# A change to a kernel

A Trainium2 kernel in raw Bass. Each change is traced through the code before it is run; then its result is given, and at the end why.

## The inputs

From the reference program:

~~~python
D_MODEL = 2048
BATCH = 1
SEQ = 512
DEPTH = 1
CHUNK = 64
MEM_LEN = 256
H_A = 16
HKV_A = 2
G_A = H_A // HKV_A
HD_A = 64
WINDOW = 128
W_CH = WINDOW // CHUNK
H_B = 16
HD_B = 64
QBLK = 128
H_C = 4
HD_C = 256
NUM_BUCKETS = 32
MAX_DISTANCE = 128
A_Q = H_A * HD_A
A_KV = HKV_A * HD_A
B_W = H_B * HD_B
C_W = H_C * HD_C
N_BRANCH = 3
BRANCH_W = 1024
LN_EPS = 1e-5
SPLIT_SIZES = (A_Q, A_KV, A_KV, A_Q,
               B_W, B_W, B_W, H_B, B_W,
               C_W, C_W,
               N_BRANCH * D_MODEL)
N_IN = sum(SPLIT_SIZES)
kernel_name = "hybrid_swa_sink_fox_memxattn_deepnorm"
_drawn_inputs = setup_inputs
def setup_inputs(seed: int = 0) -> dict:
    key = jax.random.key(seed)
    ks = jax.random.split(key, 16)
    beta = (8.0 * DEPTH) ** -0.25
    f32 = jnp.float32
    x = jax.random.normal(ks[0], (BATCH, SEQ, D_MODEL), f32)
    mem = jax.random.normal(ks[1], (BATCH, MEM_LEN, D_MODEL), f32)
    ln_in_g = 1.0 + 0.02 * jax.random.normal(ks[2], (D_MODEL,), f32)
    ln_in_b = 0.02 * jax.random.normal(ks[3], (D_MODEL,), f32)
    rel_table = 0.5 * jax.random.normal(ks[4], (NUM_BUCKETS, H_A), f32)
    col_scale = jnp.concatenate([
        jnp.ones((A_Q + A_KV,), f32), jnp.full((A_KV,), beta, f32), jnp.ones((A_Q + 2 * B_W,), f32),
        jnp.full((B_W,), beta, f32), jnp.ones((H_B + B_W + 2 * C_W + N_BRANCH * D_MODEL,), f32)])
    w_in = jax.random.normal(ks[5], (DEPTH, D_MODEL, N_IN), f32) * (D_MODEL ** -0.5) * col_scale
    b_gate = 0.02 * jax.random.normal(ks[6], (DEPTH, N_BRANCH, D_MODEL), f32)
    b_forget = jnp.linspace(1.0, 6.0, H_B, dtype=f32)[None, :] + 0.1 * jax.random.normal(ks[7], (DEPTH, H_B), f32)
    sinks = 0.5 * jax.random.normal(ks[8], (DEPTH, H_A), f32)
    mkv_scale = jnp.concatenate([jnp.ones((C_W,), f32), jnp.full((C_W,), beta, f32)])
    w_mem_kv = jax.random.normal(ks[9], (DEPTH, D_MODEL, 2 * C_W), f32) * (D_MODEL ** -0.5) * mkv_scale
    w_branch = jax.random.normal(ks[10], (DEPTH, N_BRANCH, BRANCH_W, D_MODEL), f32) * (BRANCH_W ** -0.5) * beta
    w_out = jax.random.normal(ks[11], (DEPTH, D_MODEL, D_MODEL), f32) * (D_MODEL ** -0.5) * beta
    ln_g = 1.0 + 0.02 * jax.random.normal(ks[12], (DEPTH, D_MODEL), f32)
    ln_b = 0.02 * jax.random.normal(ks[13], (DEPTH, D_MODEL), f32)
    return {"x": x, "mem": mem, "ln_in_g": ln_in_g, "ln_in_b": ln_in_b, "rel_table": rel_table,
            "w_in": w_in, "b_gate": b_gate, "b_forget": b_forget, "sinks": sinks,
            "w_mem_kv": w_mem_kv, "w_branch": w_branch, "w_out": w_out, "ln_g": ln_g, "ln_b": ln_b}
def setup_inputs(seed=0):
    import zlib
    import numpy as np
    out = dict(_drawn_inputs(seed))
    spreads = {}
    factors = {'mem': 8.0,
     'ln_in_g': 2.772,
     'ln_in_b': 2.939,
     'rel_table': 8.0,
     'b_gate': 8.0,
     'b_forget': 147.072,
     'sinks': 200.0,
     'w_mem_kv': 8.0,
     'ln_g': 24.551,
     'ln_b': 23.453}
    for name, (base, spread) in spreads.items():
        noise = np.random.default_rng([zlib.crc32(name.encode()), seed]).standard_normal(out[name].shape)
        drawn = base * np.exp(spread * noise) if base else spread * noise
        out[name] = __import__('jax').numpy.asarray(drawn.astype(out[name].dtype))
    for name, factor in factors.items():
        out[name] = (out[name] * factor).astype(out[name].dtype)
    return out
~~~

## The kernel

This version passes the check below. Parts that the changes do not touch are left out, as marked.

~~~python
from contextlib import ExitStack
import concourse.bass as bass
from concourse import mybir
F32 = mybir.dt.float32
F32R = mybir.dt.float32r
BF16 = mybir.dt.bfloat16
ALU = mybir.AluOpType
ACT = mybir.ActivationFunctionType
AX = mybir.AxisListType
P = 128
D = 2048
SEQ = 512
MEM = 256
TT = SEQ // P
MT = MEM // P
KT = D // P
BW = 1024
BT = BW // P
HEADS = 16
PAIRS = HEADS // 2
HC = 4
WIN = 192
LN_EPS = 1e-5
ALPHA = 2.0 ** 0.25
NEG = -1e30
TOEP = 320
N_BRANCH = 3
AQ, AK, AV, AG = 0, 1024, 1152, 1280
BQ, BK, BV, BF, BG = 2304, 3328, 4352, 5376, 5392
CQ, CG, MG = 6416, 7440, 8464
RING = 4
LOOKAHEAD = 3
CW = 1024
CK = CW // P
OB = 512
ON = OB // 2
DVE_COLS = 1600
CH_K = 0
CH_C = CH_K + 8 * HC
CH_MC = CH_C + 8 * HC
CH_F = CH_MC + 3 * KT
CH_B = CH_F + 2
CH_MB = CH_B + 8 * PAIRS
CH_KV = CH_MB + 3 * KT
CH_A = CH_KV + 4
CH_MA = CH_A + 4 * PAIRS
CH_OUT = CH_MA + 3 * KT
OUT_CH = 16
CH_END = CH_OUT + OUT_CH * (D // (2 * OB))
JOB_K = 0
JOB_C = JOB_K + 4 * HC
JOB_MC = JOB_C + 4 * HC
JOB_F = JOB_MC + 2 * KT
JOB_B = JOB_F + 1
JOB_MB = JOB_B + 4 * PAIRS
JOB_KV = JOB_MB + 2 * KT
JOB_A = JOB_KV + 2
JOB_MA = JOB_A + 2 * PAIRS
FILL_K = 8
FILL_C = FILL_K + 6 * HC
FILL_B = FILL_C + 2 * HC
FILL_KV = FILL_B + 8 * PAIRS
FILL_A = FILL_KV + 2
class Steps:
    def __init__(self, eng, sem, per, i=0):
        self.eng, self.sem, self.per, self.i, self.n = eng, sem, per, i, 0
    def mark(self, ins):
        ins.then_inc(self.sem, 1)
        self.n += 1
    def settle(self):
        self.eng.wait_ge(self.sem, self.i * self.per + self.n)
    def close(self):
        assert self.n == self.per, (self.sem, self.n, self.per)
def q_off(qb):
    return P * (qb * (qb + 1) // 2)
def k_off(kb):
    return P * sum(TT - k for k in range(kb))
def program(nc, x, mem, ln_in_g, ln_in_b, rel_table, w_in, b_gate, b_forget, sinks,
# ... lines 79 to 83 left out
    h_dram = nc.dram_tensor("h_scratch", (TT, P, D), F32, kind="Internal").ap()
    toep = nc.dram_tensor("toeplitz_scratch", (HEADS, P, TOEP), F32, kind="Internal")
    cum_dram = nc.dram_tensor("cumlog_scratch", (HEADS, 3, SEQ), BF16, kind="Internal").ap()
    base = -(-nc.sbuf_base // 64) * 64
    def at(offset, name, shape, dtype):
        return nc.alloc_sbuf_tensor_at(name, shape, dtype, offset=base + offset)
    H_HI, H_LO, RAW, W_HI, W_LO, BR_HI, BR_LO = 0, 32768, 65536, 81920, 98304, 114688, 131072
    R1 = 147456
    CONST = R1 + 32768
    R2 = CONST + 3072
    h_hi = at(H_HI, "h_hi", [P, KT, SEQ], F32R)
    h_lo = at(H_LO, "h_lo", [P, KT, SEQ], F32R)
# ... lines 96 to 100 left out
    merged = at(R1, "merged", [P, KT, SEQ], F32)
# ... lines 102 to 168 left out
    with ExitStack() as ctx:
        def bank(name):
            return ctx.enter_context(nc.psum_tensor(name, [P, 512], F32))
        def sem(name):
            return ctx.enter_context(nc.semaphore(name))
# ... lines 174 to 186 left out
        filled = sem("fills_transposed")
        copied = sem("fills_copied")
# ... lines 189 to 227 left out
        b_exp = sem("b_exp_ready")
# ... lines 229 to 254 left out
        m_hi_ready = sem("merged_hi_ready")
        m_ready = sem("merged_split")
# ... lines 257 to 270 left out
            def load(n, slot, src, k, free=True):
                if free:
                    sp.wait_ge(lo_ready, n - RING + 1)
                    sp.sem_inc(slot_cleared, 1)
                sp.dma_start(raw[:, slot, :].rearrange("p (k n) -> p k n", k=k), src).then_inc(
                    raw_loaded[slot], 16)
            def tile(w, half, col):
                return w[half * BW:(half + 1) * BW, ds(col, P)].rearrange("(k p) n -> p k n", p=P)
# ... lines 279 to 287 left out
            def merge(ch, branch):
                with sp.Fori(0, KT // 4) as i:
                    for s in range(12):
                        col = (s // 3) * P + 4 * P * i
                        src = (tile(w_branch[0, branch], 0, col) if s % 3 == 2
                               else tile(w_in[0], s % 3, col + MG + branch * D))
                        load(ch + s + 12 * i, (ch + s) % RING, src, CK)
# ... lines 295 to 325 left out
        def _(pe):
            def product(bank_out, slot, kk, k, hi, lo, first, last):
                wh = w_hi[:, slot, kk * P:(kk + 1) * P]
                wl = w_lo[:, slot, kk * P:(kk + 1) * P]
                pe.matmul(bank_out, wl, hi[:, k, :], start=first, stop=False)
                pe.matmul(bank_out, wh, lo[:, k, :], start=False, stop=False)
                return pe.matmul(bank_out, wh, hi[:, k, :], start=False, stop=last)
            def chunk(c, per, i, job, jper, part, parts, hi, lo, width, between=None):
                b = job % 2
                if part == 0:
                    pe.wait_ge(acc_free[b], job // 2 + 1 + i * (jper // 2))
                pe.wait_ge(lo_ready, c + 1 + i * per)
                for kk in range(CK):
                    last = product(acc[b][:, 0:width], c % RING, kk, part * CK + kk, hi, lo,
                                   part == 0 and kk == 0, part == parts - 1 and kk == CK - 1)
                    if kk == CK - 1:
                        last.then_inc(multiplied, 1)
                    if between and kk in between:
                        between[kk]()
            def fill(f, i, per, tiles, done=None):
                if f >= 2:
                    pe.wait_ge(copied, f - 1 + i * per)
                for col, src in tiles:
                    last = pe.transpose(tp[f % 2][:, col:col + P], src, ident[:, :])
                last.then_inc(filled, 1)
            pe.wait_ge(ident_made, 2)
            for f in range(FILL_K):
# ... lines 353 to 366 left out
                    def turn_mv(m, f):
                        pe.wait_ge(mvt_ready, 2 * sub + m + 1 + ii * 4)
                        fill(f, ii, 12, [(t * P, mv_t[:, m, t * P:(t + 1) * P]) for t in range(MT)])
                    def turn_h(q, f):
                        if q == 0:
                            pe.wait_ge(h_ready, sub + 1 + ii * 2)
                        fill(f, ii, 12, [(kk * P, x_buf[sub][:, (4 * q + kk) * P:(4 * q + kk + 1) * P])
                                         for kk in range(4)])
# ... lines 375 to 384 left out
                def c_scores_stage():
                    pe.wait_ge(q_ready, 2 + 2 * i)
                    pe.wait_ge(head_loaded[0], 16 + 16 * i)
                    for qt in range(TT):
                        for d in range(2):
                            last = pe.matmul(sc[qt // 2][:, (qt % 2) * MEM:(qt % 2 + 1) * MEM],
                                             c_q[:, d, qt * P:(qt + 1) * P], mk_head[:, d, :],
                                             start=d == 0, stop=d == 1)
                        if qt % 2:
                            last.then_inc(c_scores, 1)
                def c_turn_stage():
                    pe.wait_ge(c_probs, 1 + i)
                    for kb in range(MT):
                        fill(FILL_C + kb, i, 2, [(qt * P, c_p[:, qt, kb * P:(kb + 1) * P])
                                                 for qt in range(TT)])
                def c_values_stage():
                    pe.wait_ge(copied, FILL_C + 2 + 2 * i)
                    pe.wait_ge(head_loaded[1], 16 + 16 * i)
                    for d in range(2):
                        for kb in range(MT):
                            last = pe.matmul((ob, sc[2])[d][:, :], mv_head[:, kb, d * P:(d + 1) * P],
                                             c_pt[:, kb, :], start=kb == 0, stop=kb == MT - 1)
                        last.then_inc(c_o, 1)
# ... lines 408 to 410 left out
            def merge(ch, job, branches_done, first_hooks=None):
                def merge_pass(i, hooks):
                    for u in range(4):
                        for part in range(2):
                            chunk(ch + 3 * u + part, 12, i, job + 2 * u, 8, part, 2, h_hi, h_lo, SEQ,
                                  hooks.get(3 * u + part))
                        if u == 0:
                            pe.wait_ge(branch_ready, branches_done)
                        chunk(ch + 3 * u + 2, 12, i, job + 2 * u + 1, 8, 0, 1, br_hi, br_lo, SEQ)
                if first_hooks:
                    merge_pass(0, first_hooks)
                with pe.Fori(1 if first_hooks else 0, KT // 4) as i:
                    merge_pass(i, {})
            merge(CH_MC, JOB_MC, BT)
            for s in range(2):
                chunk(CH_F + s, 0, 0, JOB_F, 0, s, 2, h_hi, h_lo, SEQ)
            pe.wait_ge(made, 1)
            with pe.Fori(0, PAIRS) as i:
                def b_scores_stage(hh):
                    if hh == 0:
                        pe.wait_ge(k_ready, 1 + i)
                        pe.wait_ge(q_ready, 2 * HC + 1 + i)
                        pe.wait_ge(cum_loaded[0], 16 + 16 * i)
                        pe.wait_ge(cum_loaded[1], 16 + 16 * i)
                    half = slice(hh * 64, hh * 64 + 64)
                    for qb, b, col in ((1, 1, 0), (0, 0, 0), (2, 0, P), (3, 2, 0)):
                        nk = (qb + 1) * P
                        rng = slice(qb * P, (qb + 1) * P)
                        pe.matmul(sc[b][:, col:col + nk], q_rows[:, hh, rng], k_rows[:, hh, 0:nk],
                                  start=True, stop=False)
                        pe.matmul(sc[b][:, col + qb * P:col + nk], ident_b[:, :], causal[:, :],
                                  start=False, stop=False)
                        last = pe.matmul(sc[b][:, col:col + nk], b_q[half, rng], b_k[half, 0:nk],
                                         start=False, stop=True)
                        if qb != 0:
                            last.then_inc(b_scores, 1)
                def b_turn_stage(hh):
                    pe.wait_ge(b_probs, hh + 1 + 2 * i)
                    for kb in range(TT):
                        fill(FILL_B + 4 * hh + kb, i, 8,
                             [((qb - kb) * P, b_p[:, q_off(qb) + kb * P:q_off(qb) + (kb + 1) * P])
                              for qb in range(kb, TT)])
                def b_turn_v():
                    pe.wait_ge(vt_ready, 1 + i)
                    for t in range(TT):
                        last = pe.transpose(ob[:, t * P:(t + 1) * P], b_vt[:, t * P:(t + 1) * P], ident[:, :])
                    last.then_inc(v_turned, 1)
                def b_values_stage(hh):
                    pe.wait_ge(copied, FILL_B + 4 * hh + 4 + 8 * i)
                    if hh == 0:
                        pe.wait_ge(v_ready, 1 + i)
                    half = slice(hh * 64, hh * 64 + 64)
                    for kb in range(TT):
                        last = pe.matmul(ob[half, kb * P:SEQ], b_v[:, kb, half],
                                         b_pt[:, k_off(kb):k_off(kb + 1)], start=kb == 0,
                                         stop=kb == TT - 1)
                    if hh == 1:
                        last.then_inc(b_o, 1)
                def second(hh):
                    b_turn_stage(0)
                    b_scores_stage(1)
                hooks = {4: {3: lambda: b_scores_stage(0)}, 5: {7: lambda: second(0)},
                         6: {3: b_turn_v, 7: lambda: b_values_stage(0)},
                         7: {3: lambda: b_turn_stage(1), 7: lambda: b_values_stage(1)}}
                for s in range(8):
                    chunk(CH_B + s, 8, i, JOB_B + s // 2, 4, s % 2, 2, h_hi, h_lo, SEQ, hooks.get(s))
            merge(CH_MB, JOB_MB, 2 * BT)
            def a_turn_v():
                pe.wait_ge(vt_ready, PAIRS + 1)
                fill(FILL_KV, 0, 0, [(t * P, a_vt[:, t * P:(t + 1) * P]) for t in range(TT)])
                fill(FILL_KV + 1, 0, 0, [(t * P, a_vt[:, t * P + 64:(t + 1) * P + 64])
                                         for t in range(TT - 1)])
            for s in range(4):
                chunk(CH_KV + s, 0, 0, JOB_KV + s // 2, 0, s % 2, 2, h_hi, h_lo, SEQ,
                      {3: a_turn_v} if s == 2 else None)
            pe.wait_ge(k_ready, PAIRS + 1)
            score_banks = ((sc[0], sc[1]), (sc[2], ob))
            def a_scores_stage(i, g):
                pe.wait_ge(q_ready, 2 * HC + PAIRS + 1 + i)
                pe.wait_ge(gated, 2 * BT + i)
                for t in range(TT):
                    skip = 64 if t == 0 else 0
                    for hh in range(2):
                        half = slice(hh * 64, hh * 64 + 64)
                        last = pe.matmul(
                            score_banks[t // 2][hh][:, t % 2 * WIN + skip:(t % 2 + 1) * WIN],
                            a_q[half, t * P:(t + 1) * P],
                            a_k[half, g, t * P - 64 + skip:(t + 1) * P], start=True, stop=True)
                    if t % 2:
                        last.then_inc(a_scores, 1)
            def a_turn_stage(i, t):
                tiles = []
                for hh in range(2):
                    if t:
                        tiles.append((2 * hh * P, a_p[:, t, hh, 0:P]))
                    tiles.append(((2 * hh + 1) * P, a_p[:, t, hh, 64:WIN]))
                pe.wait_ge(a_probs, t + 1 - 4 + 4 * i)
                fill(FILL_A + t - 4, i, 4, tiles)
            def a_values_stage(i, g):
                kv = slice(g * 64, g * 64 + 64)
                pe.wait_ge(copied, FILL_A + 4 * i)
                for hh in range(2):
                    for t in range(TT):
                        rows = slice(hh * 64, hh * 64 + 64)
                        last = pe.matmul(ob[rows, t * P:(t + 1) * P], a_v[:, t, kv],
                                         a_ptb[:, t, hh, :], start=True, stop=t == 0)
                        if t:
                            last = pe.matmul(ob[rows, t * P:t * P + 64], a_vh[0:64, t - 1, kv],
                                             a_pta[:, t, hh, :], start=False, stop=True)
                last.then_inc(a_o, 1)
            def a_last_hooks(i, g):
                return {0: {2: lambda: (a_turn_stage(i, 0), a_turn_stage(i, 1)),
                            6: lambda: (a_turn_stage(i, 2), a_turn_stage(i, 3))},
                        1: {2: lambda: a_values_stage(i, g)}}
            def a_pass(i, g, last_g):
                hooks = {} if last_g is None else a_last_hooks(i, last_g)
                hooks[2] = {2: lambda: a_scores_stage(i, g)}
                for s in range(4):
                    chunk(CH_A + s, 4, i, JOB_A + s // 2, 2, s % 2, 2, h_hi, h_lo, SEQ, hooks.get(s))
            a_pass(0, 0, None)
            with pe.Fori(1, PAIRS // 2) as i:
                a_pass(i, 0, 0)
            a_pass(PAIRS // 2, 1, 0)
            with pe.Fori(PAIRS // 2 + 1, PAIRS) as i:
                a_pass(i, 1, 1)
            merge(CH_MA, JOB_MA, 3 * BT, a_last_hooks(PAIRS, 1))
            def out_product(o, c, at_k, width, k, t, first, last):
                tok = slice(t * P, (t + 1) * P)
                wh = w_hi[:, c % RING, at_k * width:(at_k + 1) * width]
                wl = w_lo[:, c % RING, at_k * width:(at_k + 1) * width]
                pe.matmul(o, h_hi[:, k, tok], wl, start=first, stop=False)
                pe.matmul(o, h_lo[:, k, tok], wh, start=False, stop=False)
                return pe.matmul(o, h_hi[:, k, tok], wh, start=False, stop=last)
            with pe.Fori(0, D // (2 * OB)) as i:
                pe.wait_ge(out_free, 1 + 3 * TT * i)
                for c0, width, banks in ((0, OB, wide_banks), (8, ON, narrow_banks)):
                    n = CW // width
                    for s in range(KT // n):
                        c = CH_OUT + c0 + s
                        pe.wait_ge(lo_ready, c + 1 + OUT_CH * i)
                        for kk in range(n):
                            k = n * s + kk
                            pe.wait_ge(m_ready, k + 1)
                            for t in range(TT):
                                last = out_product(banks[t][:, 0:width], c, kk, width, k, t, k == 0,
# ... lines 556 to 574 left out
        def _(act):
            def split_hi(c, per=0, i=0):
                n = c + LOOKAHEAD
                if isinstance(i, int) and n + per * i >= CH_END:
                    return
                slot = n % RING
                act.wait_ge(raw_loaded[slot], 16 * (n // RING + 1) + i * (16 * per // RING))
                if n >= RING:
                    act.wait_ge(multiplied, n - RING + 1 + i * per)
                act.activation(w_hi[:, slot, :], raw[:, slot, :], ACT.Copy).then_inc(hi_ready, 1)
            def job_done(c, per=0, i=0):
                act.wait_ge(multiplied, c + 1 + i * per)
            for f in range(FILL_K):
                act.wait_ge(filled, f + 1)
                act.activation(mem_hi[:, 2 * f:2 * f + 2, :],
                               tp[f % 2][:, :].rearrange("p (k m) -> p k m", k=2), ACT.Copy)\
# ... lines 591 to 593 left out
            def ln_guess(steps, dst, n, ready, done, count):
                act.wait_ge(ready, count)
                steps.mark(act.activation(small[:, 1, 0:n], small[:, 0, 0:n], ACT.Ln))
                steps.settle()
                act.activation(dst, small[:, 1, 0:n], ACT.Exp, scale=-0.5).then_inc(done, 1)
            steps = Steps(act, ln_act, TT + 1)
            ln_guess(steps, small[:, 2, 0:1], 1, var_ready, rstd_ready, 1)
            for i in range(HC):
                c0 = CH_K + 8 * i
                def h_part(q):
                    f = FILL_K + 6 * i + 2 + q
                    act.wait_ge(filled, f + 1)
                    act.activation(h_hi[:, 4 * q:4 * q + 4, i * P:(i + 1) * P],
                                   tp[f % 2][:, :].rearrange("p (k m) -> p k m", k=4), ACT.Copy)\
                        .then_inc(h_hi_ready, 1)
                def mv_part(m):
                    job_done(c0 + 2 * m + 1)
                    if i:
                        act.wait_ge(mv_copied, 2 * i + m - 1)
                    j = JOB_K + 4 * i + m
                    act.activation(mv_t[:, m, :], acc[j % 2][:, 0:MEM], ACT.Copy).then_inc(mvt_ready, 1)
                    act.wait_ge(mvt_ready, 2 * i + m + 1)
                    act.sem_inc(acc_free[j % 2], 1)
                def mk_part(m):
                    job_done(c0 + 5 + 2 * m)
                    j = JOB_K + 4 * i + 2 + m
                    act.activation(mk_all[:, 2 * i + m, :], acc[j % 2][:, 0:MEM], ACT.Copy)\
                        .then_inc(acc_free[j % 2], 1)
# ... lines 622 to 637 left out
            def tanh_half(j, dst):
                act.activation(dst, acc[j % 2][:, :], ACT.Tanh, scale=0.5).then_inc(tanh_ready, 1)
# ... lines 640 to 665 left out
            def merge(ch, job, branch, first_hooks=None):
                def merge_pass(i, hooks):
                    for s in range(12):
                        if s in hooks:
                            hooks[s]()
                        u = s // 3
                        if s % 3 == 2:
                            job_done(ch + 3 * u + 1, 12, i)
                            act.activation(gate[u % 2][:, :], acc[(job + 2 * u) % 2][:, :], ACT.Tanh,
                                           bias=half_bg[:, ds(branch * KT + u + 4 * i, 1)], scale=0.5)\
                                .then_inc(gate_ready, 1)
                            act.wait_ge(gate_ready, (2 - branch) * KT + u + 1 + 4 * i)
                            act.sem_inc(acc_free[(job + 2 * u) % 2], 1)
                        split_hi(ch + s, 12, i)
                if first_hooks:
                    merge_pass(0, first_hooks)
                with act.Fori(1 if first_hooks else 0, KT // 4) as i:
                    merge_pass(i, {})
# ... lines 684 to 690 left out
            with act.Fori(0, PAIRS) as i:
                def b_exps(hh):
                    for n, (b, parts) in enumerate(((1, ((1, 0),)), (0, ((0, 0), (2, P))), (2, ((3, 0),)))):
                        act.wait_ge(b_negmax, 3 * hh + n + 1 + 6 * i)
                        for qb, col in parts:
                            w = (qb + 1) * P
                            last = act.activation(b_p[:, q_off(qb):q_off(qb) + w], sc[b][:, col:col + w],
                                                  ACT.Exp, bias=neg_max[:, 4 * hh + qb:4 * hh + qb + 1],
                                                  accum_out=row_sum[:, 4 * hh + qb:4 * hh + qb + 1])
                            last.then_inc(b_exp, 1)
                for s in range(8):
                    if s == 4:
                        job_done(CH_B + 3, 8, i)
                        act.activation(b_q[:, :], acc[(JOB_B + 1) % 2][:, :], ACT.Copy, scale=0.125)\
                            .then_inc(q_ready, 1)
                        act.wait_ge(q_ready, 2 * HC + 1 + i)
                        act.sem_inc(acc_free[(JOB_B + 1) % 2], 1)
                    if s == 5:
                        b_exps(0)
                    if s == 6:
                        job_done(CH_B + 5, 8, i)
                        act.activation(b_vt[:, :], acc[(JOB_B + 2) % 2][:, :], ACT.Copy).then_inc(vt_ready, 1)
                        act.wait_ge(vt_ready, 1 + i)
                        act.sem_inc(acc_free[(JOB_B + 2) % 2], 1)
                        b_exps(1)
                    split_hi(CH_B + s, 8, i)
                job_done(CH_B + 7, 8, i)
                tanh_half(JOB_B + 3, b_e[:, :])
                act.wait_ge(gated, BT + 1 + i)
                act.activation(br_hi[:, ds(i, 1), :], b_e[:, :].unsqueeze(1), ACT.Copy)\
                    .then_inc(br_hi_ready, 1)
            merge(CH_MB, JOB_MB, 1)
            for s in range(4):
                if s == 2:
                    job_done(CH_KV + 1)
                    act.activation(a_vt[:, :], acc[JOB_KV % 2][:, :], ACT.Copy).then_inc(vt_ready, 1)
                    act.wait_ge(vt_ready, PAIRS + 1)
                    act.sem_inc(acc_free[JOB_KV % 2], 1)
                split_hi(CH_KV + s)
            def a_branch_hi(i):
                act.wait_ge(gated, 2 * BT + i)
                act.activation(br_hi[:, ds(i - 1, 1), :], a_e[:, :].unsqueeze(1), ACT.Copy)\
                    .then_inc(br_hi_ready, 1)
            def a_pass(i, first):
                for s in range(4):
                    if s == 2:
                        job_done(CH_A + 1, 4, i)
                        act.activation(a_q[:, :], acc[JOB_A % 2][:, :], ACT.Copy, scale=0.125)\
                            .then_inc(q_ready, 1)
                        act.wait_ge(q_ready, 2 * HC + PAIRS + 1 + i)
                        act.sem_inc(acc_free[JOB_A % 2], 1)
                        if not first:
                            a_branch_hi(i)
                    if s == 3:
                        for t in range(TT):
                            first_key = 64 if t == 0 else 0
                            if t % 2 == 0:
                                act.wait_ge(a_negmax, t // 2 + 1 + 2 * i)
                                e = sink_exp[:, 2 * t:2 * t + 4]
                                act.activation(e, e, ACT.Exp).then_inc(a_exp, 1)
                            for hh in range(2):
                                c = 2 * t + hh
                                p = a_p[:, t, hh, first_key:WIN]
                                act.activation(p, p, ACT.Exp, bias=neg_max[:, c:c + 1],
                                               accum_out=row_sum[:, c:c + 1]).then_inc(a_exp, 1)
                    split_hi(CH_A + s, 4, i)
                job_done(CH_A + 3, 4, i)
                act.wait_ge(branch_ready, 2 * BT + i)
                tanh_half(JOB_A + 1, a_e[:, :])
# ... lines 760 to 763 left out
            def merged_hi(k):
                act.wait_ge(merged_added, KT + k + 1)
                act.activation(h_hi[:, k, :], merged[:, k, :], ACT.Copy).then_inc(m_hi_ready, 1)
            job_done(CH_OUT - 2)
            for k in range(4):
# ... lines 769 to 785 left out
        def _(dve):
            def split_lo(c, per=0, i=0):
                n = c + LOOKAHEAD
                if isinstance(i, int) and n + per * i >= CH_END:
                    return
                slot = n % RING
                dve.wait_ge(hi_ready, n + 1 + i * per)
                dve.tensor_tensor(w_lo[:, slot, :], raw[:, slot, :], w_hi[:, slot, :].bitcast(F32),
                                  ALU.subtract).then_inc(lo_ready, 1)
            def job_done(c, per=0, i=0):
                dve.wait_ge(multiplied, c + 1 + i * per)
            def stats_of(dst, src, steps):
                for q in range(4):
                    steps.mark(dve.bn_stats(dst[:, q, :], src[:, q * 512:(q + 1) * 512]))
            def refine(n, var, steps):
                y, a, r = small[:, 2, 0:n], small[:, 5, 0:n], small[:, 3, 0:n]
                steps.mark(dve.tensor_tensor(a, y, y, ALU.mult))
                steps.settle()
                steps.mark(dve.tensor_tensor(a, a, var, ALU.mult))
                steps.settle()
                steps.mark(dve.tensor_scalar(a, a, -0.5, 1.5, ALU.mult, ALU.add))
                steps.settle()
                steps.mark(dve.tensor_tensor(r, a, y, ALU.mult))
                steps.settle()
# ... lines 810 to 827 left out
            def ln_first(t):
                dve.wait_ge(x_loaded[t % 2], 16 * (t // 2 + 1))
                stats_of(stats[:, 0:4, :], x_buf[t % 2], steps)
                steps.settle()
                steps.mark(dve.bn_aggr(mv[:, 0, :], stats[:, 0:4, :]))
                steps.settle()
                dve.tensor_scalar(small[:, 0, 0:1], mv[:, 0, 1:2], LN_EPS, None, ALU.add)\
                    .then_inc(var_ready, 1)
            def ln_second(t):
                dve.wait_ge(rstd_ready, t + 1)
                refine(1, small[:, 0, 0:1], steps)
                dve.tensor_scalar(x_buf[t % 2][:, :], x_buf[t % 2][:, :], mv[:, 0, 0:1], small[:, 3, 0:1],
                                  ALU.subtract, ALU.mult).then_inc(xhat_ready, 1)
            ln_first(0)
            for c in range(-LOOKAHEAD, 0):
                split_lo(c)
            ln_second(0)
            for i in range(HC):
                c0 = CH_K + 8 * i
                def mv_part(m):
                    f = FILL_K + 6 * i + m
                    dve.wait_ge(filled, f + 1)
                    col = (2 * i + m) * P
                    dve.tensor_copy(mv_all[:, :, col:col + P],
                                    tp[f % 2][:, 0:MEM].rearrange("p (t d) -> p t d", t=MT))\
                        .then_inc(copied, 1)
                    dve.wait_ge(copied, f + 1)
                    dve.sem_inc(mv_copied, 1)
                def h_part(q):
                    f = FILL_K + 6 * i + 2 + q
                    dve.wait_ge(h_hi_ready, 4 * i + q + 1)
                    part = (slice(None), slice(4 * q, 4 * q + 4), slice(i * P, (i + 1) * P))
                    dve.tensor_tensor(h_lo[part], tp[f % 2][:, :].rearrange("p (k m) -> p k m", k=4),
                                      h_hi[part].bitcast(F32), ALU.subtract).then_inc(copied, 1)
                for s in range(8):
                    if s == 0 and i + 1 < TT:
# ... lines 864 to 878 left out
            def silu(j, jper, i, e, dst, count, steps):
                dve.wait_ge(tanh_ready, count)
                steps.mark(dve.tensor_scalar(e, e, 0.5, 0.5, ALU.mult, ALU.add))
                steps.settle()
                dve.tensor_tensor(dst, acc[j % 2][:, :], e, ALU.mult).then_inc(acc_free[j % 2], 1)
            def silu_done(j, jper, i):
                dve.wait_ge(acc_free[j % 2], j // 2 + 2 + i * (jper // 2))
            with dve.Fori(0, HC) as i:
                steps = Steps(dve, dve_c, 3, i)
                for s in range(8):
# ... lines 889 to 894 left out
                    if s == 6:
                        silu(JOB_C + 2, 4, i, c_e[:, 0, :], c_sg[:, 0, :], 1 + 2 * i, steps)
                        for kb in range(MT):
                            dve.wait_ge(filled, FILL_C + kb + 1 + 2 * i)
                            dve.tensor_copy(c_pt[:, kb, :], tp[(FILL_C + kb) % 2][:, :]).then_inc(copied, 1)
                    split_lo(CH_C + s, 8, i)
                    if s == 5:
# ... lines 902 to 921 left out
            def merge(ch, job, branch, first_hooks=None):
                first = (1 - branch) * KT
                if branch == 1:
                    for b in range(2):
                        dve.wait_ge(acc_free[b], (JOB_F + 1 - b) // 2 + 1)
                def merge_pass(i, hooks):
                    steps = Steps(dve, dve_m[branch], 4 if branch == 2 else 8, i)
                    def half_gate(u):
                        dve.wait_ge(gate_ready, (2 - branch) * KT + u + 1 + 4 * i)
                        steps.mark(dve.tensor_scalar(gate[u % 2][:, :], gate[u % 2][:, :], 0.5, 0.5,
                                                     ALU.mult, ALU.add))
                        steps.settle()
                    def add_term(u):
                        job_done(ch + 3 * u + 2, 12, i)
                        b = (job + 2 * u + 1) % 2
                        tile = merged[:, ds(u + 4 * i, 1), :]
                        if branch == 2:
                            dve.tensor_tensor(tile, acc[b][:, :].unsqueeze(1),
                                              gate[u % 2][:, :].unsqueeze(1), ALU.mult)\
                                .then_inc(acc_free[b], 1)
                        else:
                            steps.mark(dve.tensor_tensor(term[:, :], acc[b][:, :], gate[u % 2][:, :],
                                                         ALU.mult))
                            steps.settle()
                            dve.sem_inc(acc_free[b], 1)
                            dve.tensor_tensor(tile, tile, term[:, :].unsqueeze(1), ALU.add)\
                                .then_inc(merged_added, 1)
                            dve.wait_ge(merged_added, first + u + 1 + 4 * i)
                    for s in range(12):
                        if s % 3 == 2:
                            half_gate(s // 3)
                        if s % 3 == 0 and s:
                            add_term(s // 3 - 1)
                        split_lo(ch + s, 12, i)
                        if s in hooks:
                            hooks[s]()
                    add_term(3)
                    steps.close()
                if first_hooks:
                    merge_pass(0, first_hooks)
                with dve.Fori(1 if first_hooks else 0, KT // 4) as i:
                    merge_pass(i, {})
# ... lines 964 to 988 left out
            steps.settle()
            steps.mark(dve.tensor_tensor(f_n[:, :], f_z[:, :], f_parts[:, 1, :], ALU.subtract))
            steps.settle()
            steps.mark(dve.tensor_copy(f_parts[:, 2, :], f_n[:, :]))
# ... lines 993 to 995 left out
            with dve.Fori(0, PAIRS) as i:
                steps = Steps(dve, dve_b, 3, i)
                def b_max(hh):
                    for n, (b, parts) in enumerate(((1, ((1, 0),)), (0, ((0, 0), (2, P))), (2, ((3, 0),)))):
                        dve.wait_ge(b_scores, 3 * hh + n + 1 + 6 * i)
                        for qb, col in parts:
                            last = dve.tensor_reduce(neg_max[:, 4 * hh + qb:4 * hh + qb + 1],
                                                     sc[b][:, col:col + (qb + 1) * P], AX.X, ALU.max,
                                                     negate=True)
                        last.then_inc(b_negmax, 1)
                def b_normalise(hh):
                    dve.wait_ge(b_exp, 4 * hh + 4 + 8 * i)
                    steps.mark(dve.reciprocal(row_inv[:, 4 * hh:4 * hh + 4], row_sum[:, 4 * hh:4 * hh + 4]))
                    steps.settle()
                    for qb in range(TT):
                        p = b_p[:, q_off(qb):q_off(qb + 1)]
                        last = dve.tensor_scalar(p, p, row_inv[:, 4 * hh + qb:4 * hh + qb + 1], None,
                                                 ALU.mult)
                    last.then_inc(b_probs, 1)
                def b_copies(hh):
                    for kb in range(TT):
                        f = FILL_B + 4 * hh + kb
                        dve.wait_ge(filled, f + 1 + 8 * i)
                        dve.tensor_copy(b_pt[:, k_off(kb):k_off(kb + 1)],
                                        tp[f % 2][:, 0:(TT - kb) * P]).then_inc(copied, 1)
                for s in range(8):
                    if s == 2:
                        job_done(CH_B + 1, 8, i)
                        dve.tensor_copy(b_k[:, :], acc[JOB_B % 2][:, :]).then_inc(k_ready, 1)
                        dve.wait_ge(k_ready, 1 + i)
                        dve.sem_inc(acc_free[JOB_B % 2], 1)
                    if s == 5:
                        b_max(0)
                    if s == 6:
                        b_copies(0)
                        b_max(1)
                        dve.wait_ge(v_turned, 1 + i)
                        dve.tensor_copy(b_v[:, :, :], ob[:, :].rearrange("p (t d) -> p t d", t=TT))\
                            .then_inc(v_ready, 1)
                    split_lo(CH_B + s, 8, i)
                    if s == 5:
                        b_normalise(0)
                    if s == 6:
                        b_normalise(1)
                b_copies(1)
                silu(JOB_B + 3, 4, i, b_e[:, :], b_sg[:, :], 2 * HC + 1 + i, steps)
                silu_done(JOB_B + 3, 4, i)
                dve.wait_ge(b_o, 1 + i)
                dve.tensor_tensor(b_e[:, :], ob[:, :], b_sg[:, :], ALU.mult).then_inc(gated, 1)
                dve.wait_ge(br_hi_ready, BT + 1 + i)
                dve.tensor_tensor(br_lo[:, ds(i, 1), :], b_e[:, :].unsqueeze(1),
                                  br_hi[:, ds(i, 1), :].bitcast(F32), ALU.subtract)\
                    .then_inc(branch_ready, 1)
                steps.close()
            merge(CH_MB, JOB_MB, 1)
            for s in range(4):
                if s == 3:
                    dve.wait_ge(filled, FILL_KV + 1)
                    dve.tensor_copy(a_v[:, :, :], tp[FILL_KV % 2][:, :].rearrange("p (t d) -> p t d", t=TT))\
                        .then_inc(copied, 1)
                    dve.wait_ge(filled, FILL_KV + 2)
                    dve.tensor_copy(a_vh[:, :, :], tp[(FILL_KV + 1) % 2][:, 0:(TT - 1) * P]
                                    .rearrange("p (t d) -> p t d", t=TT - 1)).then_inc(copied, 1)
# ... lines 1059 to 1069 left out
            score_banks = ((sc[0], sc[1]), (sc[2], ob))
            def a_copies(i, tiles):
                for t in tiles:
                    f = FILL_A + t - 4
                    dve.wait_ge(filled, f + 1 + 4 * i)
                    turned = tp[f % 2][:, :].rearrange("p (h x q) -> p h x q", h=2, x=2)
                    if t:
                        dve.tensor_copy(a_pta[:, t, :, :], turned[0:64, :, 0, 0:64])
                    dve.tensor_copy(a_ptb[:, t, :, :], turned[:, :, 1, :]).then_inc(copied, 1)
            def a_gate(i):
                dve.wait_ge(a_o, i)
                dve.tensor_tensor(a_e[:, :], ob[:, :], a_sg[:, :], ALU.mult).then_inc(gated, 1)
            def a_branch_lo(i):
                dve.wait_ge(br_hi_ready, 2 * BT + i)
                dve.tensor_tensor(br_lo[:, ds(i - 1, 1), :], a_e[:, :].unsqueeze(1),
                                  br_hi[:, ds(i - 1, 1), :].bitcast(F32), ALU.subtract)\
                    .then_inc(branch_ready, 1)
# ... lines 1087 to 1119 left out
            def a_normalise(i, steps):
                for tp2 in range(2):
# ... lines 1122 to 1127 left out
                    for t in (2 * tp2, 2 * tp2 + 1):
                        first = 64 if t == 0 else 0
                        for hh in range(2):
                            p = a_p[:, t, hh, first:WIN]
                            last = dve.tensor_scalar(p, p, row_inv[:, 2 * t + hh:2 * t + hh + 1], None,
                                                     ALU.mult)
                        last.then_inc(a_probs, 1)
            def a_pass(i, first):
                steps = Steps(dve, dve_a, 21, i)
                for s in range(4):
                    if s == 2:
                        if not first:
                            a_branch_lo(i)
                        dve.wait_ge(bias_loaded, 16 + 16 * i)
                        dve.wait_ge(zeroed, 2)
                        steps.mark(dve.tensor_tensor(a_bias[:, :, :], a_bias[:, :, :],
                                                     window_mask[:, :].unsqueeze(1).broadcast_to((P, 2, WIN)),
                                                     ALU.add))
                    split_lo(CH_A + s, 4, i)
                    if s == 0 and not first:
                        a_copies(i, (0, 1, 2, 3))
                    if s == 1 and not first:
                        a_gate(i)
                    if s == 2:
                        a_probs_stage(i, steps)
                a_normalise(i, steps)
                silu(JOB_A + 1, 2, i, a_e[:, :], a_sg[:, :], 2 * HC + PAIRS + 1 + i, steps)
                silu_done(JOB_A + 1, 2, i)
                steps.close()
            a_pass(0, True)
            with dve.Fori(1, PAIRS) as i:
                a_pass(i, False)
            merge(CH_MA, JOB_MA, 0, {0: lambda: a_copies(PAIRS, (0, 1, 2, 3)),
                                     1: lambda: (a_gate(PAIRS), a_branch_lo(PAIRS))})
            dve.wait_ge(m_ready, 4)
            def merged_lo(k):
                dve.wait_ge(m_hi_ready, k + 1)
                dve.tensor_tensor(h_lo[:, k, :], merged[:, k, :], h_hi[:, k, :].bitcast(F32),
                                  ALU.subtract).then_inc(m_ready, 1)
            steps = Steps(dve, dve_o, TT * (D // ON + 1))
            def add_residual(t, first, y):
                width = y.shape[-1]
                dve.scalar_tensor_tensor(out=resid[:, t, first:first + width],
                                         in0=resid[:, t, first:first + width], scalar=ALPHA, in1=y,
                                         op0=ALU.mult, op1=ALU.add).then_inc(out_free, 1)
                add_residual.n += 1
                dve.wait_ge(out_free, 3 + add_residual.n)
                for col in range(first, first + width, ON):
                    steps.mark(dve.bn_stats(stats2[:, t, col // ON, :], resid[:, t, col:col + ON]))
# ... lines 1177 to 1223 left out
        def _(pool):
# ... lines 1225 to 1255 left out
            for t in range(TT):
# ... lines 1257 to 1263 left out
                if t >= 1 and t + 1 < TT:
                    pool.wait_ge(h_stored[(t - 1) % 2], 16 * ((t - 1) // 2 + 1))
                    pool.wait_ge(filled, FILL_K + 6 * t)
                    pool.dma_start(x_buf[(t + 1) % 2][:, :], x_t[t + 1]).then_inc(x_loaded[(t + 1) % 2], 16)
            pool.wait_ge(h_stored[1], 32)
# ... lines 1269 to 1282 left out
            def cum_rows(heads):
                rows = heads.rearrange("h r n -> r h n")
                pool.dma_start(q_rows[0:3, :, :], rows).then_inc(cum_loaded[0], 16)
                pool.dma_start(k_rows[3:6, :, :], rows).then_inc(cum_loaded[1], 16)
            cum_rows(cum_dram[0:2])
            with pool.Fori(1, PAIRS) as i:
                pool.wait_ge(b_o, i)
                cum_rows(cum_dram[ds(2 * i, 2)])
            pool.wait_ge(toep_stored, 16)
            pool.wait_ge(k_ready, PAIRS + 1)
            def bias(h):
                src = toep.ap()[h].rearrange("h q l -> h (q l)")
                src = src[:, P - 1:P - 1 + P * (TOEP - 1)].rearrange("h (q l) -> q h l", l=TOEP - 1)
                pool.dma_start(a_bias[:, :, :], src[:, :, 0:WIN]).then_inc(bias_loaded, 16)
            bias(slice(0, 2))
            with pool.Fori(1, PAIRS) as i:
                pool.wait_ge(a_biased, i)
                bias(ds(2 * i, 2))
            pool.wait_ge(multiplied, CH_OUT)
            pool.wait_ge(branch_ready, 3 * BT)
            pool.dma_start(resid[:, :, :], h_dram.rearrange("t p d -> p t d")).then_inc(resid_loaded, 16)
            pool.dma_start(g2_row[:, :], ln_g[0].partition_broadcast(P)).then_inc(rows2_loaded, 16)
            pool.dma_start(b2_row[:, :], ln_b[0].partition_broadcast(P)).then_inc(rows2_loaded, 16)
            for k in range(4):
                pool.wait_ge(m_hi_ready, k + 1)
                pool.tensor_tensor(h_lo[:, k, :], merged[:, k, :], h_hi[:, k, :].bitcast(F32),
                                   ALU.subtract).then_inc(m_ready, 1)
            pool.wait_ge(rows2_loaded, 32)
            for t in range(TT):
                z = resid[:, t, DVE_COLS:D]
                pool.wait_ge(var2_ready, t + 1)
                pool.tensor_scalar(small[:, 2, t:t + 1], mv[:, t, 1:2], LN_EPS, None, ALU.add)\
                    .then_inc(pool_step, 1)
                pool.wait_ge(pool_step, 5 + TT + 2 * t + 1)
                pool.tensor_tensor(small[:, 3, t:t + 1], small[:, 2, t:t + 1], minus_half[:, :], ALU.pow)\
                    .then_inc(rstd2_ready, 1)
                pool.wait_ge(norm_done, t + 1)
                pool.tensor_tensor(z, z, g2_row[:, DVE_COLS:D], ALU.mult).then_inc(pool_step, 1)
                pool.wait_ge(pool_step, 5 + TT + 2 * t + 2)
                pool.tensor_tensor(z, z, b2_row[:, DVE_COLS:D], ALU.add).then_inc(pool_out, 1)
_INS = ["x", "mem", "ln_in_g", "ln_in_b", "rel_table", "w_in", "b_gate", "b_forget", "sinks",
# ... lines 1324 to 1337 left out
def kernel(**inputs):
# ... lines 1339 to 1343 left out
    for name in _INS + ["bucket_onehot"]:
        a = np.ascontiguousarray(_bucket_onehot() if name == "bucket_onehot" else inputs[name])
        arrays[f"in_{name}"] = a
        args.append(nc.dram_tensor(f"in_{name}", a.shape, mybir.dt.from_np(a.dtype),
                                   kind="ExternalInput").ap())
    args.append(nc.dram_tensor("out", (1, SEQ, D), F32, kind="ExternalOutput").ap())
# ... lines 1350 to 1353 left out
~~~

## The check

Each version is built for the chip and then run in the instruction-level simulator with its race detector on. The run must end, and the outputs must be finite and agree with the reference within bounds. A version can fail by a data race, a semaphore race, a deadlock, NaN or inf, wrong values, a read of memory that it has not written, or a refusal by the build. The simulator fills memory that was never written with NaN and refuses most reads of bytes that still belong to an earlier tile.

## Change 1, to the kernel above

~~~diff
--- before.py
+++ after.py
@@ -444,9 +444,9 @@
                                          start=False, stop=True)
                         if qb != 0:
                             last.then_inc(b_scores, 1)
-                def b_turn_stage(hh):
+                def b_turn_stage(hh, key_blocks):
                     pe.wait_ge(b_probs, hh + 1 + 2 * i)
-                    for kb in range(TT):
+                    for kb in key_blocks:
                         fill(FILL_B + 4 * hh + kb, i, 8,
                              [((qb - kb) * P, b_p[:, q_off(qb) + kb * P:q_off(qb) + (kb + 1) * P])
                               for qb in range(kb, TT)])
@@ -466,12 +466,12 @@
                                          stop=kb == TT - 1)
                     if hh == 1:
                         last.then_inc(b_o, 1)
-                def second(hh):
-                    b_turn_stage(0)
-                    b_scores_stage(1)
-                hooks = {4: {3: lambda: b_scores_stage(0)}, 5: {7: lambda: second(0)},
-                         6: {3: b_turn_v, 7: lambda: b_values_stage(0)},
-                         7: {3: lambda: b_turn_stage(1), 7: lambda: b_values_stage(1)}}
+                hooks = {4: {3: lambda: b_scores_stage(0)},
+                         5: {7: lambda: (b_turn_stage(0, (0, 1)), b_scores_stage(1))},
+                         6: {0: lambda: b_turn_stage(0, (2, 3)), 4: b_turn_v,
+                             7: lambda: b_values_stage(0)},
+                         7: {2: lambda: b_turn_stage(1, (0, 1)), 4: lambda: b_turn_stage(1, (2, 3)),
+                             7: lambda: b_values_stage(1)}}
                 for s in range(8):
                     chunk(CH_B + s, 8, i, JOB_B + s // 2, 4, s % 2, 2, h_hi, h_lo, SEQ, hooks.get(s))
             merge(CH_MB, JOB_MB, 2 * BT)
@@ -519,9 +519,9 @@
                                              a_pta[:, t, hh, :], start=False, stop=True)
                 last.then_inc(a_o, 1)
             def a_last_hooks(i, g):
-                return {0: {2: lambda: (a_turn_stage(i, 0), a_turn_stage(i, 1)),
-                            6: lambda: (a_turn_stage(i, 2), a_turn_stage(i, 3))},
-                        1: {2: lambda: a_values_stage(i, g)}}
+                return {0: {3: lambda: (a_turn_stage(i, 0), a_turn_stage(i, 1)),
+                            7: lambda: (a_turn_stage(i, 2), a_turn_stage(i, 3))},
+                        1: {3: lambda: a_values_stage(i, g)}}
             def a_pass(i, g, last_g):
                 hooks = {} if last_g is None else a_last_hooks(i, last_g)
                 hooks[2] = {2: lambda: a_scores_stage(i, g)}
@@ -1012,8 +1012,8 @@
                         last = dve.tensor_scalar(p, p, row_inv[:, 4 * hh + qb:4 * hh + qb + 1], None,
                                                  ALU.mult)
                     last.then_inc(b_probs, 1)
-                def b_copies(hh):
-                    for kb in range(TT):
+                def b_copies(hh, key_blocks):
+                    for kb in key_blocks:
                         f = FILL_B + 4 * hh + kb
                         dve.wait_ge(filled, f + 1 + 8 * i)
                         dve.tensor_copy(b_pt[:, k_off(kb):k_off(kb + 1)],
@@ -1027,8 +1027,9 @@
                     if s == 5:
                         b_max(0)
                     if s == 6:
-                        b_copies(0)
+                        b_copies(0, (0, 1))
                         b_max(1)
+                        b_copies(0, (2, 3))
                         dve.wait_ge(v_turned, 1 + i)
                         dve.tensor_copy(b_v[:, :, :], ob[:, :].rearrange("p (t d) -> p t d", t=TT))\
                             .then_inc(v_ready, 1)
@@ -1037,7 +1038,7 @@
                         b_normalise(0)
                     if s == 6:
                         b_normalise(1)
-                b_copies(1)
+                b_copies(1, (0, 1, 2, 3))
                 silu(JOB_B + 3, 4, i, b_e[:, :], b_sg[:, :], 2 * HC + 1 + i, steps)
                 silu_done(JOB_B + 3, 4, i)
                 dve.wait_ge(b_o, 1 + i)
@@ -1143,9 +1144,11 @@
                         steps.mark(dve.tensor_tensor(a_bias[:, :, :], a_bias[:, :, :],
                                                      window_mask[:, :].unsqueeze(1).broadcast_to((P, 2, WIN)),
                                                      ALU.add))
+                    if s == 0 and not first:
+                        a_copies(i, (0, 1))
                     split_lo(CH_A + s, 4, i)
                     if s == 0 and not first:
-                        a_copies(i, (0, 1, 2, 3))
+                        a_copies(i, (2, 3))
                     if s == 1 and not first:
                         a_gate(i)
                     if s == 2:
@@ -1298,15 +1301,15 @@
             with pool.Fori(1, PAIRS) as i:
                 pool.wait_ge(a_biased, i)
                 bias(ds(2 * i, 2))
+            for k in range(4):
+                pool.wait_ge(m_hi_ready, k + 1)
+                pool.tensor_tensor(h_lo[:, k, :], merged[:, k, :], h_hi[:, k, :].bitcast(F32),
+                                   ALU.subtract).then_inc(m_ready, 1)
             pool.wait_ge(multiplied, CH_OUT)
             pool.wait_ge(branch_ready, 3 * BT)
             pool.dma_start(resid[:, :, :], h_dram.rearrange("t p d -> p t d")).then_inc(resid_loaded, 16)
             pool.dma_start(g2_row[:, :], ln_g[0].partition_broadcast(P)).then_inc(rows2_loaded, 16)
             pool.dma_start(b2_row[:, :], ln_b[0].partition_broadcast(P)).then_inc(rows2_loaded, 16)
-            for k in range(4):
-                pool.wait_ge(m_hi_ready, k + 1)
-                pool.tensor_tensor(h_lo[:, k, :], merged[:, k, :], h_hi[:, k, :].bitcast(F32),
-                                   ALU.subtract).then_inc(m_ready, 1)
             pool.wait_ge(rows2_loaded, 32)
             for t in range(TT):
                 z = resid[:, t, DVE_COLS:D]
~~~

### Trace

1. The hunks in order.
 - PE `b_turn_stage(hh, key_blocks)`: the fills of one head can be split. Touches `tp[0..1]`, `b_p`, `filled`, `copied`, `b_probs`.
 - PE hooks in the B loop: head 0's fills kb 2,3 move behind `b_scores_stage(1)`, into chunk 6 kk 0. `b_turn_v` moves to kk 4, and head 1's fills go to chunk 7 kk 2 and kk 4.
 - PE `a_last_hooks`: positions 2, 6, 2 become 3, 7, 3.
 - DVE `b_copies(hh, key_blocks)`: at s == 6, blocks 0,1 come before `b_max(1)` and blocks 2,3 after it. The late call copies all four for head 1.
 - DVE `a_pass`: copies of t 0,1 come before `split_lo(CH_A)`, and t 2,3 after.
 - Pool: four `h_lo` subtractions move ahead of the `multiplied`/`branch_ready` waits and three DMAs.

2. Fill numbering, B loop, i = 0. Fills are FILL_B + 0..3 for head 0 and + 4..7 for head 1. The issue order on PE is still 0,1,2,3,4,5,6,7, so `filled` counts keep their meaning. DVE copies also run 0,1,2,3, then 4..7, so `copied` counts hold. Per pass there are 8 of each, matching `per` = 8. FILL_B is 8+24+8 = 40, which is even, so kb 2 uses tp[0] and kb 3 uses tp[1]. Fill 42 waits `copied` >= 41, which is the copy of fill 40. At i = 3 the wait is 65, and at i = 7 it is 97, each the copy of that pass's fill 0. The tp banks are guarded.

3. Is there a deadlock at s = 6? PE after chunk 5 does fills 0,1, then scores(1), then chunk 6 kk 0. Chunk 6 needs `lo_ready` for CH_B+6, produced by DVE at s = 3, and its accumulator, freed by ACT at s = 4. Fill 2 then needs copy 0, which DVE makes first at s = 6. DVE's `b_max(1)` needs scores(1), already issued without further waits. DVE's copies 2,3 need PE's fills 2,3, and those need copies 0,1. `v_turned` needs `b_turn_v` at kk 4, which needs `vt_ready`, set by ACT after chunk 5. No cycle appears.

4. Chunk 7: fills 4,5 wait `b_probs` >= 2, set by `b_normalise(1)` after DVE's `split_lo(CH_B + 6)`. That split needs ACT's split of CH_B+9, which needs `multiplied` for chunk 5 only. Fill 6 needs copy of fill 4, made by `b_copies(1, ...)` after DVE's s = 7 split. That split of CH_B+10 needs `multiplied` through chunk 6 only, so it can proceed while chunk 7 stands.

5. `b_p` has no head index: both heads use `b_p[:, q_off(qb)...]`. Who overwrites head 0's probabilities? ACT's `b_exps(1)` at s == 6 writes `b_p[:, q_off(qb):q_off(qb) + w]` for qb 1, then 0 and 2, then 3. Columns: q_off = 0, 128, 384, 768, so qb 2 covers 384..767 and qb 3 covers 768..1279.

6. What does PE read late? Fill kb 2 reads `b_p` at q_off(2)+256 = 640..767 and q_off(3)+256 = 1024..1151. Fill kb 3 reads q_off(3)+384 = 1152..1279. All lie inside ACT's writes for qb 2 and 3 of head 1.

7. What orders those reads before those writes? In the old order, fills 0..3 all preceded `b_scores_stage(1)` on PE. The Trainium skill's tensor-engine page says matmuls complete in program order, so a `b_scores` increment of head 1 implied those transposes were done. The chain was `b_scores` to `b_max(1)`, then `b_negmax`, then ACT.

8. In the new order scores(1) comes after fills 0,1 only. Chain for n = 1 at i = 0: PE increments `b_scores` to 5, DVE waits `b_scores` >= 5 and reduces, then `b_negmax` reaches 5, and ACT waits `b_negmax` >= 5 and writes qb 0 and 2. DVE's earlier wait was `filled` for fills 0,1 (>= 42). Its wait for fill 2, `filled` >= 43, is in `b_copies(0, (2, 3))`, after the whole of `b_max(1)`. It therefore gives ACT nothing.

9. Could another ACT wait close it? Before `b_exps(1)`, ACT has `job_done(CH_B + 5)`, met by chunk 5's last matmul, ahead of every fill of head 0. It also has its own `vt_ready`. Earlier `split_hi(CH_B + 5)` needs `multiplied` for chunk 4. `split_hi(CH_B + 6)` comes after the exps and waits only for chunk 5. None covers the transposes inside chunk 6 after kk 0. ACT's write of 640..767 and PE's read of it are unordered, and likewise 1024..1279 against the qb 3 write.

10. A middle pass (i = 3) and the last (i = 7) add the same offsets to each wait, so the gap is present in every pass, including the first. In practice PE may run fills 2,3 before ACT gets there, since DVE has three reduction groups to do, but that is timing and not an edge.

11. PSUM of scores(1): sc banks 0..2 were read by head 0's exps, and `b_probs` >= 1, waited on in fills 0,1, follows `b_exp` = 4. That part stays ordered. `b_pt` writes of kb 2,3 precede values(0), which waits `copied` FILL_B+4. `ob` for `b_turn_v` precedes values(0) through `v_ready`.

12. A branch: fills 0,1 now at kk 3 of chunk 0, and DVE waits for them before splitting CH_A+3. Chunk 0 needs slice CH_A, split earlier, and its accumulator, freed by ACT in the previous pass, so no cycle. Fills 2,3 at kk 7 wait for copies 0,1, made first. `a_o` comes in chunk 1, whose weights are already split. The same positions serve the CH_MA merge, where DVE's hook order is unchanged.

13. Pool: `m_hi_ready` comes from `merged_hi`, after ACT's `job_done(CH_OUT - 2)`, which follows the last product reading `h_lo` (u = 3, part 1 is CH_OUT-2). ACT also waits `merged_added`. The later waits before the resid DMA still stand. The three DMAs merely follow, and the `m_ready` order to 4 holds. The operands are SBUF tensors already legal on Pool.

14. Lines of `a_probs_stage` and `a_normalise` are partly left out; the finding does not rest on them.

15. Weighing: no hang, no changed count, no space change. The fault met first is in B pass 0: PE transposes of head 0's key blocks 2,3 read `b_p` while ACT's exponentials for head 1 may write it, and no semaphore connects them. The expected report is a data race on `b_p`. Wrong values would be only a schedule-dependent consequence.

Verdict before the run: it fails with a data race (chance of passing: 4 in 100).

### Result

The version failed with a data race.

~~~text
RaceCondition: Single-core race (core 0)
WRITE(b_probs_103) without proper synchronization with prior op READ(b_probs_103) which is PE instruction #3109, but this WRITE is only synchronized with PE instructions through #3102.
Prior Instruction I-2496 :  PE Matmult wait:S[fills_copied]>=R[PE_tmp_2493] out=[dt.float32@transposed0_set:[[512, 128], [1, 128]]] in=[dt.float32@ident_57_set:[[128, 128], [1, 128]], dt.float32@b_probs_103_set+640:[[1280, 128], [1, 128]]] start_tensor_calc=True stop_tensor_calc=True is_transpose=True tile_size=(128, 128) tile_position=(0, 0) 
Current Instruction I-5619 : ACT Activation out=[dt.float32@b_probs_103_set+384:[[1280, 128], [1, 384]], dt.float32@row_sum_67_set+6:[[8, 128], [1, 1]]] in=[dt.float32@scores0_set+128:[[512, 128], [1, 384]], dt.float32@neg_max_66_set+6:[[8, 128], [1, 1]], 1, 0] func=ActivationFunctionType.Exp  update:S[b_exp_ready]++1
~~~

## Trying a fix

Steps 6 to 9 found this: I-2496 is fill kb 2's transpose reading `b_p` at +640, PE #3109; I-5619 is head 1's qb 2 exponential, covered through #3102. ACT must wait for fill FILL_B + 3; waiting there preserves PE's split order.

~~~diff
--- before.py
+++ after.py
@@ -713,4 +713,5 @@
                         act.wait_ge(vt_ready, 1 + i)
                         act.sem_inc(acc_free[(JOB_B + 2) % 2], 1)
+                        act.wait_ge(filled, FILL_B + 4 + 8 * i)
                         b_exps(1)
                     split_hi(CH_B + s, 8, i)
~~~

Fill FILL_B + 3 raises `filled` to FILL_B + 4 + 8i, so every head 0 transpose precedes ACT's writes. The new risk is a cycle, but fills 2 and 3 need only copies 0 and 1, which DVE makes before `b_max(1)`, and chunk 6 already has its slice and accumulator. No count changes. The moved A fills and Pool subtractions look ordered; left-out lines keep some doubt. Chance of passing: 90 in 100.

The patched version passed the check.

The run confirms that the wait removes the race without a deadlock; the patched version was not run on a chip. The patch cures the fault and keeps every hunk of the change. It gives up the overlap of head 1's first exponential group, qb 1 in columns 128 to 383, with fills 2 and 3, which do not read those columns. The moved A fills and Pool subtractions passed with the rest, not alone.

## Why change 1 failed

The deciding rule comes from the code and the message: a write on one engine needs a path through semaphores from an earlier read of the same bytes on another engine. Before the change, PE's program order put all four fills ahead of head 1's `b_scores` increments, so that chain protected `b_p`. The Trainium skill's overview calls unsynced concurrent access to one memory a real hazard. A chip could therefore transpose head 1's exponentials on their way into head 0's `b_pt`.

The trace in hindsight. The forecast was right, and by the real cause. Steps 5 to 9 decided it: step 5 saw the shared `b_p`, step 6 placed the late reads, step 7 named the old protection, and steps 8 and 9 ruled out the other waits. Step 10's remark on practical timing was a guess and carried no weight. Step 14 set left-out lines aside. The patched version settles for the simulator the doubts on deadlock, the A branch and the moved Pool subtractions, because it keeps all of them.

To carry over. When reads of a buffer are moved behind the instruction whose increment used to imply them, follow the chain from that increment to the next writer of the buffer. Check that this chain or some other path still puts every moved read before each write that overlaps its bytes.
